# A change to a kernel

A Trainium2 kernel in raw Bass. Each change is traced through the code before it is run; then its result is given, and at the end why.

## The inputs

From the reference program:

~~~python
D_MODEL = 1024
BATCH = 1
SEQ = 256
DEPTH = 2
GRID_W = 64
CTX_LEN = 256
N_HEADS = 8
N_KV_HEADS = 2
HEAD_DIM = 64
GROUP = N_HEADS // N_KV_HEADS
ATTN_W = N_HEADS * HEAD_DIM
KV_W = N_KV_HEADS * HEAD_DIM
CONV_W = D_MODEL // 2
CONV_K = 3
WINDOW = 128
BLOCK = 128
D_FF = 2816
ROPE_THETA = 10000.0
EPS = 1e-6
N_MOD = 9
NEG_INF = -1e30
PROJ_SIZES = (ATTN_W, KV_W, KV_W, CONV_W, CONV_W, CONV_W, D_MODEL, D_MODEL)
PROJ_W = ATTN_W + 2 * KV_W + 3 * CONV_W + 2 * D_MODEL
kernel_name = 'hybrid_dit_gqa_sink_shortconv_macaron'
_drawn_inputs = setup_inputs
def setup_inputs(seed: int = 0) -> dict:
    key = jax.random.key(seed)
    ks = jax.random.split(key, 20)
    def nrm(k, shape, scale):
        return jax.random.normal(k, shape, jnp.float32) * scale
    return {
        'x': nrm(ks[0], (BATCH, SEQ, D_MODEL), 1.0),
        'c': nrm(ks[1], (BATCH, D_MODEL), 1.0),
        'ctx': nrm(ks[2], (BATCH, CTX_LEN, D_MODEL), 1.0),
        'c_ctx': nrm(ks[3], (D_MODEL,), 1.0),
        'w_ada': nrm(ks[4], (DEPTH, D_MODEL, N_MOD * D_MODEL), 0.5 * D_MODEL ** -0.5),
        'b_ada': nrm(ks[5], (DEPTH, N_MOD * D_MODEL), 0.02),
        'norm_w': 1.0 + nrm(ks[6], (DEPTH, 3, D_MODEL), 0.02),
        'ffn1_wi': nrm(ks[7], (DEPTH, D_MODEL, 2 * D_FF), D_MODEL ** -0.5),
        'ffn1_wo': nrm(ks[8], (DEPTH, D_FF, D_MODEL), D_FF ** -0.5),
        'w_in': nrm(ks[9], (DEPTH, D_MODEL, PROJ_W), D_MODEL ** -0.5),
        'conv_w': nrm(ks[10], (DEPTH, CONV_K, CONV_W), CONV_K ** -0.5),
        'sink': nrm(ks[11], (DEPTH, N_HEADS), 0.5),
        'w_oa': nrm(ks[12], (DEPTH, ATTN_W, D_MODEL), ATTN_W ** -0.5),
        'w_ob': nrm(ks[13], (DEPTH, CONV_W, D_MODEL), CONV_W ** -0.5),
        'w_out': nrm(ks[14], (DEPTH, D_MODEL, D_MODEL), D_MODEL ** -0.5),
        'ffn2_wi': nrm(ks[15], (DEPTH, D_MODEL, 2 * D_FF), D_MODEL ** -0.5),
        'ffn2_wo': nrm(ks[16], (DEPTH, D_FF, D_MODEL), D_FF ** -0.5),
        'final_norm_w': 1.0 + nrm(ks[17], (D_MODEL,), 0.02),
    }
def setup_inputs(seed=0):
    import zlib
    import numpy as np
    out = dict(_drawn_inputs(seed))
    spreads = {}
    factors = {'ctx': 3.357, 'norm_w': 4.582, 'sink': 8.0, 'final_norm_w': 2.88}
    for name, (base, spread) in spreads.items():
        noise = np.random.default_rng([zlib.crc32(name.encode()), seed]).standard_normal(out[name].shape)
        drawn = base * np.exp(spread * noise) if base else spread * noise
        out[name] = __import__('jax').numpy.asarray(drawn.astype(out[name].dtype))
    for name, factor in factors.items():
        out[name] = (out[name] * factor).astype(out[name].dtype)
    return out
~~~

## The kernel

This version passes the check below. Parts that the changes do not touch are left out, as marked.

~~~python
from contextlib import ExitStack
import numpy as np
import concourse.bass as bass
from concourse import mybir
P = 128
F32 = mybir.dt.float32
F32R = mybir.dt.float32r
ALU = mybir.AluOpType
ACT = mybir.ActivationFunctionType
AX_X = mybir.AxisListType.X
D = 1024
DC = D // P
SEQ = 256
CTX = 256
TOK = SEQ + CTX
DEPTH = 2
NMOD = 9
# ... lines 18 to 23 left out
DFF = 2816
FC = DFF // P
GROUPS = FC // 2
# ... lines 27 to 36 left out
RING = 4
PIECE = 8 * P
V_NORM, V_CONV, V_FIN, V_C = 0, 48, 72, 80
V_BADA = 96
NVEC = V_BADA + DEPTH * NMOD * DC
# ... lines 42 to 57 left out
SHORT_AT = 112
def span(t):
    at = SHORT_AT if t == SEQ else 0
    return slice(at, at + t)
WI_P, WO_P, OA_P, OB_P, OUT_P = 4 * GROUPS, FC, CC, CC, DC
UNITS = ["kv", "q0", "q1", "c0", "u0", "b0", "c1", "u1", "b1"] + [f"g{i}" for i in range(8)]
PROJ_P = 2 * len(UNITS)
ACT_UNITS = [u for u, k in enumerate(UNITS) if k[0] in "qkcg"]
DVE_UNITS = [u for u, k in enumerate(UNITS) if k[0] in "ub"]
def piece_plan():
    first, n, ways = {}, 0, []
    for l in range(DEPTH):
        for name, count in (("wi1", WI_P), ("wo1", WO_P), ("proj", PROJ_P), ("oa", OA_P), ("ob", OB_P),
                            ("out", OUT_P), ("wi2", WI_P), ("wo2", WO_P)):
            first[name, l] = n
            ways += [4 if name == "proj" and 2 <= j < 6 else 2 if name == "oa" else 1 for j in range(count)]
            n += count
    at, loaded = [0] * RING, []
    for j, w in enumerate(ways):
        at[j % RING] += 16 * w
# ... lines 78 to 84 stand in the diff
    return (m + 4) % 8
def build(nc, x, c, ctx, c_ctx, w_ada, b_ada, norm_w, ffn1_wi, ffn1_wo, w_in, conv_w, sink, w_oa, w_ob, w_out,
          ffn2_wi, ffn2_wo, final_norm_w, consts, out):
    stack = ExitStack()
    with stack:
        def sb(name, shape, dt=F32):
            return stack.enter_context(nc.sbuf_tensor(name, shape, dt))
# ... lines 92 to 99 stand in the diff
        T = sb("T", [P, 4, TOK])
        cst = sb("cst", [P, N_CONST])
        VT = sb("VT", [P, NVEC])
        mod = sb("mod", [P, DEPTH * NMOD, DC, 2])
        normA = sb("normA", [P, DC, 2])
        gateH = sb("gateH", [P, DC, 2])
        cact = sb("cact", [P, 2, DC])
        sinkP = sb("sinkP", [P, DEPTH * HEADS])
        sinkN = sb("sinkN", [P, DEPTH * HEADS])
# ... lines 109 to 125 stand in the diff
            with ExitStack() as s:
                def mb(name, shape, dt=F32):
                    return s.enter_context(nc.sbuf_tensor(name, shape, dt))
                QH = mb("QH", [P, 4, TOK], F32R)
                QL = mb("QL", [P, 4, TOK], F32R)
                KH = mb("KH", [P, TOK], F32R)
                KL = mb("KL", [P, TOK], F32R)
                V32 = mb("V32", [P, TOK])
                VH = mb("VH", [P, 4, P], F32R)
                VL = mb("VL", [P, 4, P], F32R)
# ... lines 136 to 140 left out
                with ExitStack() as s2:
                    GB = s2.enter_context(nc.sbuf_tensor("GB", [P, DC, TOK], F32))
# ... lines 143 to 146 left out
            with ExitStack() as s:
                xin = s.enter_context(nc.sbuf_tensor("xin", [P, 4, D], F32))
                vin = s.enter_context(nc.sbuf_tensor("vin", [P, 3, P], F32))
                ada0a = s.enter_context(nc.sbuf_tensor("ada0a", [P, 4, D], F32))
                s.enter_context(nc.sbuf_tensor("around_rows", [P, 9, P], F32))
                ada0b = s.enter_context(nc.sbuf_tensor("ada0b", [P, 8, D], F32))
            with ExitStack() as s:
                yout = s.enter_context(nc.sbuf_tensor("yout", [P, 2, D], F32))
        ps = [stack.enter_context(nc.psum_tensor(f"ps{i}", [P, TOK], F32)) for i in range(8)]
# ... lines 156 to 162 stand in the diff
        lo_done = sem("lo_done")
        w_used = sem("w_used")
        in_vec, in_x, in_c, in_sink = sem("in_vec"), sem("in_x"), sem("in_c"), sem("in_sink")
        ada0_loaded = [sem(f"ada0_loaded{i}") for i in range(4)]
        ada_loaded = [sem(f"ada_loaded{i}") for i in range(4)]
        ada_used = sem("ada_used")
        bank5_zero = sem("bank5_zero")
# ... lines 170 to 175 stand in the diff
        x_ready = sem("x_ready")
        sq_done = sem("sq_done")
        sq_four = sem("sq_four")
        sq_pair = sem("sq_pair")
        mean_mm = sem("mean_mm")
        rms = sem("rms")
        rms_diag = sem("rms_diag")
        rms_row = sem("rms_row")
        hp_done = sem("hp_done")
        h_hi, h_lo = sem("h_hi"), sem("h_lo")
        a_out, g_silu = sem("a_out"), sem("g_silu")
        g_prod, g_hi, g_lo = sem("g_prod"), sem("g_hi"), sem("g_lo")
        acc_mm = sem("acc_mm")
        oa_out, ob_out, ob_sum = sem("oa_out"), sem("ob_out"), sem("ob_sum")
        m_hi, m_lo = sem("m_hi"), sem("m_lo")
        proj_act, proj_dve = sem("proj_act"), sem("proj_dve")
        rope_mm, rope_done, q_hi, q_lo = sem("rope_mm"), sem("rope_done"), sem("q_hi"), sem("q_lo")
        v_T, v_hi, v_lo = sem("v_T"), sem("v_hi"), sem("v_lo")
        y_hi, y_lo = sem("y_hi"), sem("y_lo")
        s_mm, s_max, p_exp, p_norm = sem("s_mm"), sem("s_max"), sem("p_exp"), sem("p_norm")
        pt_mm, pt_hi, pt_lo = sem("pt_mm"), sem("pt_hi"), sem("pt_lo")
        pv_mm, o_hi, o_lo = sem("pv_mm"), sem("o_hi"), sem("o_lo")
        vec_step = sem("vec_step")
        fin_ready, fin_T, fin_out, stored = sem("fin_ready"), sem("fin_T"), sem("fin_out"), sem("stored")
        def wait(eng, s, v):
            if not isinstance(v, int) or v > 0:
                eng.wait_ge(s, v)
        T_AFTER = [TOK, TOK, TOK, TOK, TOK, SEQ, SEQ]
        T_NORM = [TOK, TOK, TOK, TOK, TOK, SEQ, SEQ]
        def halves(t):
            return t // SEQ
        def x_count(r, m):
            n = sum(DC * (1 if q == 0 else halves(T_AFTER[q])) for q in range(r))
            return n + (m + 1) * (1 if r == 0 else halves(T_AFTER[r]))
        def h_count(v, m):
            return sum(DC * halves(T_NORM[q]) for q in range(v)) + (m + 1) * halves(T_NORM[v])
        def h_span(v, hf):
            at = hf * SEQ + (SHORT_AT if T_NORM[v] == SEQ else 0)
# ... lines 214 to 230 left out
        def _(sp):
# ... lines 232 to 266 left out
            def ffn_loads(l, name, wi, wo):
                n0 = FIRST["wi" + name, l]
                def group(i, half):
                    for j in range(2 * half, 2 * half + 2):
                        load_columns(n0, j, wi, half, i * (2 * P) + (j % 2) * DFF, i)
# ... lines 272 to 285 left out
            for l in range(DEPTH):
# ... lines 287 to 289 left out
                for u, kind in enumerate(UNITS[:9]):
                    i = int(kind[1]) if kind != "kv" else 0
                    for kh in range(2):
                        if kind[0] == "q":
                            n = n0 + 2 * u + kh
                            slot_free(n, 0)
                            dst = raw[:, n % RING, :].rearrange("p (k b r d) -> p k b r d", k=4, b=2, r=2)
                            for b in range(2):
                                for r in range(2):
                                    col = Q0 + (2 * i + b + 4 * r) * HD
                                    sp.dma_start(dst[:, :, b, r, :], wv[:, 4 * kh:4 * kh + 4, col:col + HD]
                                                 ).then_inc(loaded[n % RING], 16)
# ... lines 302 to 307 left out
                for b in range(4):
                    n = FIRST["oa", l] + b
                    slot_free(n, 0)
                    for r in range(2):
                        sp.dma_start(raw[r * HD:(r + 1) * HD, n % RING, :],
                                     w_oa[l, (b + 4 * r) * HD:(b + 4 * r + 1) * HD, :]).then_inc(loaded[n % RING], 16)
                for k in range(4):
                    load_rows(FIRST["ob", l], k, w_ob[l], k)
                for k in range(DC):
                    load_rows(FIRST["out", l], k, w_out[l], k)
                ffn_loads(l, "2", ffn2_wi[l], ffn2_wo[l])
            for tb in range(2):
                sp.wait_ge(fin_out, 2 * tb + 2)
                sp.dma_start(out[0, tb * P:(tb + 1) * P, :], yout[:, tb, :]).then_inc(stored, 16)
# ... lines 322 to 337 stand in the diff
                    if i < 2:
                        pool.wait_ge(sq_done, DC * v + k + 1)
                    else:
                        pool.wait_ge(sq_four, 3 * v + 2)
# ... lines 342 to 361 stand in the diff
            mm = nc.tensor.matmul
            def triple(dst, wa, wb, ra, rb, start, stop, group_check=True):
                kw = {} if group_check else {"skip_group_check": True}
# ... lines 365 to 399 stand in the diff
                pe.wait_ge(lo_done, i * 4 + (n0 + j + 1))
                for k in range(4):
                    if k == 2 and midway is not None:
                        midway()
                    kk = 4 * kh + k
                    ws = [slice(k * 2 * P + b * P, k * 2 * P + (b + 1) * P) for b in range(2)]
                    if v is not None:
                        pe.wait_ge(h_hi, h_count(v, kk))
                        for b, w in enumerate(ws):
                            mm(ps[banks + b][:, 0:t], wH[:, s, w], hH[:, kk, cs], start=(kk == 0), stop=False,
                               skip_group_check=True)
                            mm(ps[banks + b][:, 0:t], wL[:, s, w], hH[:, kk, cs], start=False, stop=False,
                               skip_group_check=True)
                        pe.wait_ge(h_lo, h_count(v, kk))
                        for b, w in enumerate(ws):
                            last = mm(ps[banks + b][:, 0:t], wH[:, s, w], hL[:, kk, cs], start=False,
                                      stop=(kk == DC - 1), skip_group_check=True)
                        continue
                    for b, w in enumerate(ws):
                        last = triple(ps[banks + b][:, 0:t], wH[:, s, w], wL[:, s, w], hH[:, kk, cs], hL[:, kk, cs],
                                      kk == 0, kk == DC - 1, False)
                last.then_inc(w_used, 1)
            def rows_piece(n0, j, k, ra, rb, t, start, stop, i=0, bank_wait=None):
                s = (n0 + j) % RING
                pe.wait_ge(lo_done, i * 4 + (n0 + j + 1))
                for m in range(DC):
                    if bank_wait is not None:
                        bank_wait(m)
                    last = triple(ps[bank_of(m)][:, 0:t], wH[:, s, m * P:(m + 1) * P], wL[:, s, m * P:(m + 1) * P],
# ... lines 429 to 433 left out
                last.then_inc(w_used, 1)
            def last_rows(n0, k, ra, rb, t):
                pe.wait_ge(lo_done, n0 + k + 2)
                for m in range(DC):
                    for kk in (k, k + 1):
                        s = (n0 + kk) % RING
                        ws = slice(m * P, (m + 1) * P)
                        last = triple(ps[bank_of(m)][:, 0:t], wH[:, s, ws], wL[:, s, ws], ra[:, kk, span(t)], rb[:, kk, span(t)],
                                      False, kk == k + 1, False)
                    if m < DC - 1:
                        last.then_inc(acc_mm, 1)
                last.then_inc(w_used, 2)
            def keep_busy(n):
                for _ in range(n):
                    mm(ps[7][:, 0:P], ident, cst[:, 0:P], start=True, stop=True, skip_group_check=True)
            def mean_squares(v):
                t = T_NORM[v]
                wait(pe, x_ready, x_count(v, 0))
                for i, m in enumerate(SUM_TILES):
                    if v > 0 and i == 2:
                        keep_busy(BUSY[0])
                    if i == 0:
                        pe.wait_ge(sq_four, 3 * (v + 1))
                    else:
                        pe.wait_ge(sq_pair, 2 * v + i)
                    for tb in range(t // P):
# ... lines 460 to 466 stand in the diff
                for hf in range(halves(t)):
                    cs = slice(hf * SEQ, (hf + 1) * SEQ)
# ... lines 469 to 475 stand in the diff
                spread_roots(v)
            def ffn(f, v):
# ... lines 478 to 484 stand in the diff
                        wait(pe, x_ready, x_count(v, DC - 1))
                    else:
                        pe.wait_ge(a_out, i * 2 + 2 * GROUPS * f)
                    for j in range(4):
                        if j == 1 and not (static and i == 0):
# ... lines 490 to 525 stand in the diff
                    if m == 6:
                        pe.wait_ge(g_silu, 2 * GROUPS * (f + 1))
                pe.wait_ge(g_lo, 2 * GROUPS * (f + 1) - 2)
                for j in range(RING):
                    rows_piece(n0, j, j, GH, GL, t, j == 0, False, bank_wait=bank_wait if j == 0 else None)
                with pe.Fori(1, FC // RING) as i:
                    for j in range(RING):
                        rows_piece(n0, j, i * RING + j, GH, GL, t, False, False, i)
                pe.wait_ge(g_lo, 2 * GROUPS * (f + 1))
                last_rows(n0, FC - 2, GH, GL, t)
            def rope(l, bi):
# ... lines 537 to 540 left out
                mm(ps[4 + o % 2][:, 0:SEQ], rotM, T[:, min(bi, 3), 0:SEQ], start=True, stop=True).then_inc(rope_mm, 1)
# ... lines 542 to 548 left out
            def scores(l, s):
# ... lines 550 to 554 left out
                for j in range(tiles(l)):
                    if s > 0:
                        pe.wait_ge(pt_lo, tile_count(l, s - 1, j))
                    for q in range(2 if j == 2 else 1):
# ... lines 559 to 561 left out
                        dst = ps[4 + j][:, 0:TOK] if j < 2 else ps[6][:, q * CTX:(q + 1) * CTX]
                        last = triple(dst, QH[rows, b, qs], QL[rows, b, qs], KH[rows, keys], KL[rows, keys], True, True)
                    last.then_inc(s_mm, 1)
            def transpose_probs(l, s):
                for j in range(tiles(l)):
                    pe.wait_ge(p_norm, tile_count(l, s, j))
                    for q in range(4):
                        src = T[:, j, q * P:(q + 1) * P] if j < 2 else \
                            T[:, 2, (q % 2) * CTX + (q // 2) * P:(q % 2) * CTX + (q // 2 + 1) * P]
                        last = nc.tensor.transpose(ps[4 + j][:, q * P:(q + 1) * P], src, ident)
                    last.then_inc(pt_mm, 1)
            def weigh_values(l, s):
# ... lines 574 to 576 left out
                for kb in range(4):
                    ks = slice(kb * P, (kb + 1) * P)
                    last = triple(ps[7][:, 0:SEQ].rearrange("p (t q) -> p t q", t=2), VH[:, kb, :], VL[:, kb, :],
                                  PTH[:, 0:2, ks], PTL[:, 0:2, ks], kb == 0, kb == 3)
                if l == 0:
                    for kb in range(2):
                        ks = slice(kb * CTX, (kb + 1) * CTX)
                        last = triple(ps[7][:, SEQ:TOK], VH[:, 2 + kb, :], VL[:, 2 + kb, :],
                                      PTH[:, 2, ks], PTL[:, 2, ks], kb == 0, kb == 1)
                last.then_inc(pv_mm, 1)
            def mixers(l):
                v = 3 * l + 1
                t = TOK if l == 0 else SEQ
                n0 = FIRST["proj", l]
                pe.wait_ge(x_ready, x_count(v, DC - 1))
# ... lines 592 to 597 stand in the diff
                            last = nc.tensor.transpose(ps[6][:, tb * P:(tb + 1) * P], V32[:, tb * P:(tb + 1) * P],
                                                       ident)
                        last.then_inc(v_T, 1)
                    if h in (5, 7):
                        rope(l, h - 5)
                        rope(l, h - 4)
                    s, stage = divmod(h - HEAD0, 3)
# ... lines 605 to 617 left out
                for k in range(4):
                    rows_piece(FIRST["oa", l] + k, 0, k, QH, QL, t, k == 0, k == 3, bank_wait=oa_bank if k == 0 else None)
# ... lines 620 to 635 left out
            for l in range(DEPTH):
                last = nc.tensor.transpose(ps[6][:, 96 + 72 * l:96 + 72 * (l + 1)], vin[0:72, 1 + l, :],
# ... lines 638 to 640 left out
            for m in range(DC):
                if m >= 4:
                    pe.wait_ge(x_ready, m - 3)
                for tb in range(4):
                    last = nc.tensor.transpose(ps[m % 4][:, tb * P:(tb + 1) * P], xin[:, tb, m * P:(m + 1) * P], ident)
# ... lines 646 to 667 left out
        def _(act):
# ... lines 669 to 701 left out
            def silu_evac(f, t, i):
                static = isinstance(i, int)
# ... lines 704 to 707 left out
                for b in range(2):
                    act.wait_ge(g_prod, i * 2 + (2 * GROUPS * f + b + 1))
                    if static:
                        dst = GH[:, 2 * i + b, span(t)]
                    else:
                        dst = GH[:, bass.ds(i * 2 + b, 1), span(t)].rearrange("p a t -> p (a t)")
                    av(dst, T[:, 2 + b, 0:t], ACT.Copy).then_inc(g_hi, 1)
            def ffn_act(f, v):
# ... lines 716 to 723 left out
                def group(i):
                    hi(n0, 2, i)
                    hi(n0, 3, i)
                    silu_evac(f, t, i - 1)
                    hi(n0, 4, i)
                    hi(n0, 5, i)
                    value_evac(i)
# ... lines 731 to 840 left out
            for l in range(DEPTH):
# ... lines 842 to 847 left out
                shift_act(3 * l + 2, FIRST["wi2", l])
# ... lines 849 to 851 left out
        def _(dve):
            tt, ts, stt = nc.vector.tensor_tensor, nc.vector.tensor_scalar, nc.vector.scalar_tensor_tensor
            steps = [0]
            def mark(ins):
                steps[0] += 1
                ins.then_inc(vec_step, 1)
            def settle():
                dve.wait_ge(vec_step, steps[0])
            def lo(n0, j=0, i=0):
                s = (n0 + j) % RING
                if n0 + j >= PIECES and isinstance(i, int):
# ... lines 863 to 886 stand in the diff
                    add_pair(v, 4)
                add_pair(v, 6)
                dve.wait_ge(rms, v + 1)
                nb = 2 * t // P
                mark(nc.vector.reciprocal(root[:, 1, 0:nb], root[:, 0, 0:nb]))
                settle()
# ... lines 893 to 901 stand in the diff
                                                                                 ).broadcast_to([P, nk, 2]),
                         ALU.add, ALU.mult))
                settle()
            def final_scale():
                t = T_NORM[6]
                dve.wait_ge(rms_row, sum(T_NORM) // SEQ)
                for m in range(DC):
                    if m >= 2:
                        dve.wait_ge(fin_T, 2 * (m - 1))
                    stt(T[:, m % 2, 0:t], X[:, m, 0:t], VT[:, V_FIN + m:V_FIN + m + 1], ps[4][:, 0:t],
                        ALU.mult, ALU.mult).then_inc(fin_ready, 1)
            def scale_dve(v, n0):
                t = T_NORM[v]
                mi = 9 * (v // 3) + 3 * (v % 3)
                dve.wait_ge(rms_row, sum(T_NORM[:v + 1]) // SEQ)
                def scaled(m):
                    for hf in range(halves(t)):
                        cs = slice(hf * SEQ, (hf + 1) * SEQ)
                        stt(T[:, m % 2, cs], X[:, m, cs], normA[:, m, hf:hf + 1], ps[4][:, cs],
                            ALU.mult, ALU.mult).then_inc(hp_done, 1)
                def low(m):
                    for hf in range(halves(t)):
                        cs = slice(hf * SEQ, (hf + 1) * SEQ)
                        dve.wait_ge(h_hi, h_count(v, m) - halves(t) + hf + 1)
                        stt(hL[:, m, h_span(v, hf)], T[:, m % 2, cs], mod[:, mi, m, hf:hf + 1],
                            hH[:, m, h_span(v, hf)].bitcast(F32),
                            ALU.add, ALU.subtract).then_inc(h_lo, 1)
                scaled(0)
                for m in range(DC):
                    if v == 0 and m == 1:
                        lo(1)
                    if v == 0 and m == 3:
# ... lines 934 to 939 stand in the diff
                            dve.wait_ge(h_lo, h_count(v, m - 1))
# ... lines 941 to 946 stand in the diff
                        lo(n0 + 3)
            def add_pair(v, m):
                t = T_NORM[v]
                dve.wait_ge(sq_done, DC * v + m + 2)
                tt(squares[m][:, 0:t], squares[m][:, 0:t], squares[m + 1][:, 0:t], ALU.add).then_inc(sq_pair, 1)
            def residual(r):
# ... lines 953 to 959 stand in the diff
                    wait_chunk(dve, l, ("wo1", "out", "wo2")[q], m)
                    for hf in range(halves(t)):
                        cs = slice(hf * SEQ, (hf + 1) * SEQ)
                        stt(X[:, m, cs], ps[bank_of(m)][:, cs], gateH[:, m, hf:hf + 1], X[:, m, cs],
                            ALU.mult, ALU.add).then_inc(x_ready, 1)
                    if m == 6:
                        add_pair(r, 4)
            def product(f, t, i):
                for b in range(2):
                    dve.wait_ge(g_silu, i * 2 + (2 * GROUPS * f + b + 1))
                    dve.wait_ge(a_out, i * 2 + (2 * GROUPS * f + b + 1))
                    tt(T[:, 2 + b, 0:t], T[:, 2 + b, 0:t], T[:, b, 0:t], ALU.mult).then_inc(g_prod, 1)
                for b in range(2):
                    dve.wait_ge(g_hi, i * 2 + (2 * GROUPS * f + b + 1))
                    if isinstance(i, int):
                        high, low = GH[:, 2 * i + b, span(t)], GL[:, 2 * i + b, span(t)]
                    else:
                        high = GH[:, bass.ds(i * 2 + b, 1), span(t)].rearrange("p a t -> p (a t)")
                        low = GL[:, bass.ds(i * 2 + b, 1), span(t)].rearrange("p a t -> p (a t)")
                    tt(low, T[:, 2 + b, 0:t], high.bitcast(F32), ALU.subtract).then_inc(g_lo, 1)
            def ffn_dve(f, v):
# ... lines 981 to 1018 stand in the diff
                t = TOK if l == 0 else SEQ
                for bi in bis:
                    o = (bi + 1) % 5
                    dve.wait_ge(rope_mm, 5 * l + o + 1)
                    w = T[:, min(bi, 3), 0:SEQ]
                    mark(tt(ropeT[:, bi % 2, :], ps[4 + o % 2][:, 0:SEQ], sinT, ALU.mult))
                    mark(tt(w, w, cosT, ALU.mult))
                    settle()
                    tt(w, w, ropeT[:, bi % 2, :], ALU.add).then_inc(rope_done, 1)
                for bi in bis:
                    dve.wait_ge(q_hi, 5 * l + (bi + 1) % 5 + 1)
                    if bi < 4:
                        tt(QL[:, bi, 0:t], T[:, bi, 0:t], QH[:, bi, 0:t].bitcast(F32), ALU.subtract).then_inc(q_lo, 1)
                    else:
                        tt(KL[:], T[:, 3, :], KH[:].bitcast(F32), ALU.subtract).then_inc(q_lo, 1)
            def conv_taps(l, pair):
                segs = 2 if l == 0 else 1
                for k in range(CONV_K):
                    for b in range(2):
                        tap = VT[:, V_CONV + (l * CONV_K + k) * CC + 2 * pair + b:][:, 0:1]
                        src = cU[:, b, 0:segs, k:k + SEQ]
                        dst = cY[:, b, 0:segs * SEQ].rearrange("p (s t) -> p s t", s=segs)
# ... lines 1041 to 1050 left out
            def mixers_dve(l):
# ... lines 1052 to 1071 left out
                def maxima(s):
# ... lines 1073 to 1076 left out
                    for j in range(tiles(l)):
                        if j == 2:
                            dve.wait_ge(s_mm, tile_count(l, s, 2))
                            nq, src = 2, ps[6][:].rearrange("p (q k) -> p q k", q=2)
                        else:
                            if j == 0:
                                settle()
                            nq, src = 1, ps[4 + j][:]
# ... lines 1085 to 1149 left out
                def branch_sum(m):
                    dve.wait_ge(ob_out, 8 * l + m + 1)
                    tt(GB[:, m, 0:t], GB[:, m, 0:t], GA[:, m, 0:t], ALU.add).then_inc(ob_sum, 1)
# ... lines 1153 to 1163 left out
                lo(FIRST["out", l] + 2)
                branch_sum(1)
                for m in range(1, DC):
                    if m + 1 < DC:
                        branch_sum(m + 1)
                    branch_low(m)
                    if m == 3:
                        lo(FIRST["out", l] + 3)
# ... lines 1172 to 1177 stand in the diff
            for m in range(DC):
                dve.wait_ge(x_T, m + 1)
                nc.vector.tensor_copy(X[:, m, :], ps[m % 4][:]).then_inc(x_ready, 1)
            roots_dve(0)
            dve.wait_ge(in_sink, 16)
            mark(ts(sinkN[:], sinkP[:], -1.0, None, ALU.mult))
            dve.wait_ge(vec_out, 1)
            lo(0)
            rows_evac(0)
            ada_evac(0)
            scale_vector(0, 1, slice(0, 4))
            for l in range(DEPTH):
                if l > 0:
                    scale_vector(3 * l)
                scale_dve(3 * l, FIRST["wi1", l])
# ... lines 1193 to 1199 left out
                if l == 0:
                    dve.wait_ge(x_ready, x_count(2, DC - 1))
                    nc.vector.memset(ps[5][:], 0.0).then_inc(bank5_zero, 1)
# ... lines 1203 to 1229 left out
~~~

## The check

Each version is built for the chip and then run in the instruction-level simulator with its race detector on. The run must end, and the outputs must be finite and agree with the reference within bounds. A version can fail by a data race, a semaphore race, a deadlock, NaN or inf, wrong values, a read of memory that it has not written, or a refusal by the build. The simulator fills memory that was never written with NaN and refuses most reads of bytes that still belong to an earlier tile.

## Change 1, to the kernel above

~~~diff
--- before.py
+++ after.py
@@ -78,7 +78,15 @@
         loaded.append(at[j % RING])
     return first, loaded, n
 FIRST, LOADED, PIECES = piece_plan()
-ADA_IN_FFN = {0: (2, 7, 1), 1: (9, 9, 0)}
+ADA_BATCHES = ((0, "wi", 2, 4), (0, "wo", 6, 2), (1, "wi", 8, 4), (1, "wo", 12, 2), (2, "wi", 14, 4))
+def ada_batch(f, which):
+    return next((b for b, (g, w, _, _) in enumerate(ADA_BATCHES) if (g, w) == (f, which)), None)
+def ada_before(b):
+    return sum(count for _, _, _, count in ADA_BATCHES[:b])
+def ada_ready(u):
+    if u < 2:
+        return 2
+    return 2 * (2 + next(b for b, (_, _, first, count) in enumerate(ADA_BATCHES) if first <= u < first + count))
 HEAD0 = 8
 STEP_HEAD = [b + 4 * r for b in range(4) for r in range(2)]
 def bank_of(m):
@@ -92,8 +100,12 @@
         def sem(name):
             return stack.enter_context(nc.semaphore(name))
         X = sb("X", [P, DC, TOK])
-        hH = sb("hH", [P, DC, TOK], F32R)
-        hL = sb("hL", [P, DC, TOK], F32R)
+        with ExitStack() as r:
+            hH = r.enter_context(nc.sbuf_tensor("hH", [P, DC, TOK], F32R))
+            hL = r.enter_context(nc.sbuf_tensor("hL", [P, DC, TOK], F32R))
+        adaW = sb("adaW", [P, 4, D])
+        acc2 = sb("acc2", [P, 2, D])
+        sb("low_back", [P, 2, D])
         raw = sb("raw", [P, RING, PIECE])
         wH = sb("wH", [P, RING, PIECE], F32R)
         wL = sb("wL", [P, RING, PIECE], F32R)
@@ -109,17 +121,20 @@
         epsT = sb("epsT", [P, 1])
         root = sb("root", [P, 2, 8])
         stat = sb("stat", [P, 6, 4])
-        sb("to_row", [P, 112])
+        oneh = sb("oneh", [P, 16])
+        sb("to_row", [P, 96])
         with ExitStack() as r:
-            adaA = r.enter_context(nc.sbuf_tensor("adaA", [P, 2, D], F32))
+            acc = r.enter_context(nc.sbuf_tensor("acc", [P, 2, D], F32))
             with ExitStack() as s:
                 GH = s.enter_context(nc.sbuf_tensor("GH", [P, FC, TOK], F32R))
                 GL = s.enter_context(nc.sbuf_tensor("GL", [P, FC, TOK], F32R))
             with ExitStack() as s:
-                s.enter_context(nc.sbuf_tensor("hidden_front", [P, FC - 4, TOK], F32))
+                s.enter_context(nc.sbuf_tensor("products_front", [P, FC - 6, TOK], F32))
+                adaA = s.enter_context(nc.sbuf_tensor("adaA", [P, D], F32))
                 rowS = s.enter_context(nc.sbuf_tensor("rowS", [P, TOK], F32))
-                s.enter_context(nc.sbuf_tensor("hidden_mid", [P, 3 + FC - 4, TOK], F32))
-                adaB = s.enter_context(nc.sbuf_tensor("adaB", [P, 2, D], F32))
+                adaB = s.enter_context(nc.sbuf_tensor("adaB", [P, D], F32))
+                s.enter_context(nc.sbuf_tensor("products_mid", [P, 1 + FC - 4, TOK], F32))
+                adaC = s.enter_context(nc.sbuf_tensor("adaC", [P, 2, D], F32))
             with ExitStack() as s:
                 s.enter_context(nc.sbuf_tensor("before_squares", [P, 36, TOK], F32))
                 sqT = s.enter_context(nc.sbuf_tensor("sqT", [P, 4, TOK], F32))
@@ -156,7 +171,8 @@
         cosT, sinT = cst[:, 0:SEQ], cst[:, SEQ:2 * SEQ]
         o = 2 * SEQ
         ada0 = [ada0a[:, k] for k in range(4)] + [ada0b[:, k] for k in range(8)] + [xin[:, k] for k in range(4)]
-        ada = [adaA[:, 0], adaA[:, 1], adaB[:, 0], adaB[:, 1]]
+        ada_wi = [adaA[:], adaB[:], adaC[:, 0], adaC[:, 1]]
+        ada_wo = [adaW[:, k] for k in range(4)]
         rotM, ident, meanM, mask0, mask1 = (cst[:, o + j * P:o + (j + 1) * P] for j in range(5))
         loaded = [sem(f"loaded{i}") for i in range(RING)]
         hi_done = sem("hi_done")
@@ -170,6 +186,9 @@
         row_out = sem("row_out")
         ada_T = sem("ada_T")
         ada_part = sem("ada_part")
+        acc_step = sem("acc_step")
+        ada_red = sem("ada_red")
+        oneh_set = sem("oneh_set")
         ada_out = sem("ada_out")
         vec_T, vec_out, c_silu = sem("vec_T"), sem("vec_out"), sem("c_silu")
         x_T = sem("x_T")
@@ -322,16 +341,23 @@
             sp.wait_ge(stored, 32)
         @block.gpsimd
         def _(pool):
-            def load_ada(mi, k, base, i=None):
-                l, j = mi
-                need = 4 * base + k // 2 - 1
-                if i is None:
-                    wait(pool, ada_used, need)
-                    src = w_ada[l, k * P:(k + 1) * P, j * D:(j + 1) * D]
+            def load_ada(b):
+                f, which, first, count = ADA_BATCHES[b]
+                name = "12"[f % 2]
+                if b == 0:
+                    pool.wait_ge(ada_used, 8)
+                elif which == "wi":
+                    pool.wait_ge(w_used, FIRST["wi" + name, f // 2])
                 else:
-                    pool.wait_ge(ada_used, i * 4 + need)
-                    src = w_ada[l, k * P:(k + 1) * P, bass.ds(i * D + j * D, D)]
-                pool.dma_start(ada[k % 4], src).then_inc(ada_loaded[k % 4], 16)
+                    pool.wait_ge(w_used, FIRST["wo" + name, f // 2])
+                for u in range(count):
+                    l, j = divmod(first + u, NMOD)
+                    for k in range(DC):
+                        n = DC * (ada_before(b) + u) + k
+                        if n >= 4:
+                            pool.wait_ge(acc_step, 2 * (n - 4) + 2)
+                        pool.dma_start((ada_wi if which == "wi" else ada_wo)[k % 4],
+                                       w_ada[l, k * P:(k + 1) * P, j * D:(j + 1) * D]).then_inc(ada_loaded[k % 4], 16)
             def add_squares(v):
                 t = T_NORM[v]
                 for i, (m, k) in enumerate(((0, 1), (2, 3), (0, 2))):
@@ -342,20 +368,15 @@
                     nc.gpsimd.tensor_tensor(squares[m][:, 0:t], squares[m][:, 0:t], squares[k][:, 0:t], ALU.add
                                             ).then_inc(sq_four, 1)
             add_squares(0)
-            pool.wait_ge(ada_used, 8)
-            for k in range(4):
-                pool.dma_start(ada[k], w_ada[0, k * P:(k + 1) * P, 2 * D:3 * D]).then_inc(ada_loaded[k], 16)
-            for k in range(4, DC):
-                load_ada((0, 2), k, 2)
-            with pool.Fori(1, 7) as i:
-                for k in range(DC):
-                    load_ada((0, 2), k, 2, i)
+            load_ada(0)
+            load_ada(1)
             add_squares(1)
             add_squares(2)
-            with pool.Fori(0, NMOD) as i:
-                for k in range(DC):
-                    load_ada((1, 0), k, 9, i)
-            for v in range(3, 7):
+            load_ada(2)
+            load_ada(3)
+            add_squares(3)
+            load_ada(4)
+            for v in range(4, 7):
                 add_squares(v)
         @block.tensor
         def _(pe):
@@ -365,35 +386,34 @@
                 mm(dst, wa, ra, start=start, stop=False, **kw)
                 mm(dst, wa, rb, start=False, stop=False, **kw)
                 return mm(dst, wb, ra, start=False, stop=stop, **kw)
-            def ada_pair(p, base, i=None):
-                first = i is None and base < 2
+            def ada_pair(p, base):
                 for k in (2 * p, 2 * p + 1):
-                    if first:
-                        pe.wait_ge(ada0_loaded[2 * base + k // 4], 32)
-                        continue
-                    count = 16 * (2 * (base - 2) + k // 4 + 1)
-                    pe.wait_ge(ada_loaded[k % 4], count if i is None else i * 32 + count)
+                    pe.wait_ge(ada0_loaded[2 * base + k // 4], 32)
                 if p == 0:
-                    if i is None:
-                        wait(pe, row_out, base)
-                    else:
-                        pe.wait_ge(row_out, i + base)
+                    wait(pe, row_out, base)
                 for k in (2 * p, 2 * p + 1):
-                    src = ada0[8 * base + k] if first else ada[k % 4]
                     for h in range(2):
                         g = 2 * (k % 2) + h
-                        last = mm(ps[5][32 * g:32 * g + 2, :], cact[:, :, k], src[:, h * TOK:(h + 1) * TOK],
+                        last = mm(ps[5][32 * g:32 * g + 2, :], cact[:, :, k], ada0[8 * base + k][:, h * TOK:(h + 1) * TOK],
                                   start=(p == 0), stop=(p == 3), skip_group_check=True)
                 last.then_inc(ada_used, 1)
-            def ada_turn(base, i=None):
-                pe.wait_ge(row_out, base + 1 if i is None else i + (base + 1))
-                if i is None:
-                    wait(pe, ada_out, base)
-                else:
-                    pe.wait_ge(ada_out, i + base)
+            def ada_turn(n):
+                pe.wait_ge(row_out, n + 1)
+                wait(pe, ada_out, n if n < 2 else 2 * n - 2)
                 for q in range(4):
                     last = nc.tensor.transpose(ps[6][:, q * P:(q + 1) * P], rowS[:, q * P:(q + 1) * P], ident)
                 last.then_inc(ada_T, 1)
+            def ada_reduce(src, steps, at, start=False):
+                pe.wait_ge(acc_step, steps)
+                for v in range(2):
+                    for h in range(2):
+                        g = 2 * v + h
+                        last = mm(ps[5][32 * g:32 * g + 4, :], oneh[:, at:at + 4],
+                                  src[:, v, h * TOK:(h + 1) * TOK], start=start, stop=True, skip_group_check=True)
+                last.then_inc(ada_red, 1)
+            def ada_reduce_late(b):
+                for u in range(2):
+                    ada_reduce(acc[:] if u == 0 else acc2[:], 2 * DC * (ada_before(b) + u + 1), 3 - u, start=(u == 0))
             def columns_piece(n0, j, banks, kh, t, i=0, v=None, midway=None, cs=None):
                 cs = slice(0, t) if cs is None else cs
                 s = (n0 + j) % RING
@@ -460,7 +480,10 @@
                         last = mm(ps[4][:, 2 * tb:2 * tb + 2], squares[m][:, tb * P:(tb + 1) * P], meanM[:, 0:2],
                                   start=(i == 0 and tb == 0), stop=(m == SUM_TILES[-1]), skip_group_check=True)
                 last.then_inc(mean_mm, 1)
-                if v > 0:
+                if v in (1, 3):
+                    wait(pe, x_ready, x_count(v, 2))
+                    ada_reduce_late(v)
+                elif v > 0:
                     keep_busy(BUSY[1])
             def spread_roots(v):
                 t = T_NORM[v]
@@ -469,7 +492,9 @@
                     pe.wait_ge(rms_diag, sum(T_NORM[:v]) // P + 2 * (hf + 1))
                     mm(ps[4][:, cs], meanM, T[:, 2, cs], start=True, stop=True, skip_group_check=True
                        ).then_inc(rms_row, 1)
-                if v < 6:
+                if v in (1, 3):
+                    ada_turn(2 + v)
+                elif v < 6:
                     keep_busy(BUSY[2])
             def norm_pe(v):
                 mean_squares(v)
@@ -478,7 +503,7 @@
                 l, name = f // 2, "12"[f % 2]
                 t = T_NORM[v]
                 n0 = FIRST["wi" + name, l]
-                def group(i, ada_base=None, turn_base=None):
+                def group(i, turn=None):
                     static = isinstance(i, int)
                     first = static and n0 == i == 0
                     if static and i == 0:
@@ -490,36 +515,28 @@
                             pe.wait_ge(g_silu, i * 2 + 2 * GROUPS * f)
                         columns_piece(n0, j, 2 * (j % 2), j // 2, t, i, v if static and i == 0 and j in (0, 2) else None,
                                       (lambda: ada_turn(1)) if first and j == 1 else None, span(t))
-                        if ada_base is not None:
-                            if static:
-                                ada_pair(j, ada_base + i)
-                            else:
-                                ada_pair(j, ada_base, i)
-                        if turn_base is not None and j == 0:
-                            if static:
-                                ada_turn(turn_base + i - 1)
-                            else:
-                                ada_turn(turn_base - 1, i)
+                        if turn is not None and j == 1:
+                            ada_turn(turn)
                         if first and j == 0:
                             for p in range(4):
                                 ada_pair(p, 1)
-                ada0, count, g0 = ADA_IN_FFN.get(f, (None, 0, 0))
-                if g0:
-                    group(0)
-                if count:
-                    pe.wait_ge(bank5_zero, f + 1)
-                    group(g0, ada0 - g0)
-                    with pe.Fori(g0 + 1, g0 + count) as i:
-                        group(i, ada0 - g0, ada0 - g0)
-                    group(g0 + count, None, ada0 - g0)
+                b = ada_batch(f, "wi")
+                group(0)
+                if b is None:
+                    with pe.Fori(1, GROUPS) as i:
+                        group(i)
                 else:
-                    group(0)
-                if g0 + count + 1 < GROUPS:
-                    with pe.Fori(g0 + count + 1, GROUPS) as i:
-                        group(i)
+                    pe.wait_ge(oneh_set, 1)
+                    pe.wait_ge(bank5_zero, f + 2)
+                    for p in range(4):
+                        group(2 * p + 1)
+                        group(2 * p + 2)
+                        ada_reduce(acc[:], 2 * DC * (ada_before(b) + p + 1), 3 - p, start=(p == 0))
+                    group(GROUPS - 2, 2 + b)
+                    group(GROUPS - 1)
                 n0 = FIRST["wo" + name, l]
-                if count:
-                    pe.wait_ge(ada_out, ada0 + count)
+                if b is not None:
+                    pe.wait_ge(ada_out, 2 * (b + 2))
                 def bank_wait(m):
                     if m == 4:
                         pe.wait_ge(a_out, 2 * GROUPS * (f + 1))
@@ -592,6 +609,8 @@
                 for h in range(PROJ_P):
                     u, kh = h // 2, h % 2
                     if h == 3:
+                        if l == 0:
+                            pe.wait_ge(ada_out, ada_ready(7))
                         rope(l, 4)
                         pe.wait_ge(proj_act, 26 * l + 2)
                         for tb in range(4):
@@ -863,24 +882,44 @@
                     return
                 dve.wait_ge(hi_done, i * 4 + (n0 + j + 1))
                 tt(wL[:, s, :], raw[:, s, :], wH[:, s, :].bitcast(F32), ALU.subtract).then_inc(lo_done, 1)
-            def rows_evac(base, i=None):
-                dve.wait_ge(ada_used, 4 * (base + 1) if i is None else i * 4 + 4 * (base + 1))
-                if i is not None or base > 0:
-                    dve.wait_ge(ada_T, base if i is None else i + base)
+            def rows_evac(base):
+                dve.wait_ge(ada_used, 4 * (base + 1))
+                if base > 0:
+                    dve.wait_ge(ada_T, base)
                 nc.vector.tensor_copy(rowS[:], ps[5][:]).then_inc(row_out, 1)
-            def ada_evac(base, i=None):
-                dve.wait_ge(ada_T, base + 1 if i is None else i + (base + 1))
-                if i is None:
-                    dst = mod[:, 0:2, 4 * base:4 * base + 4]
-                    bias = VT[:, V_BADA:V_BADA + 2 * DC].rearrange("p (j k) -> p j k", j=2)[:, :, 4 * base:4 * base + 4]
-                else:
-                    dst = mod[:, bass.ds(i + base, 1)].rearrange("p a (h q) v -> p (a h) q v", h=2)
-                    bias = VT[:, bass.ds(i * DC + (V_BADA + base * DC), DC)].rearrange("p (h q) -> p h q", h=2)
+            def ada_evac(base):
+                dve.wait_ge(ada_T, base + 1)
+                dst = mod[:, 0:2, 4 * base:4 * base + 4]
+                bias = VT[:, V_BADA:V_BADA + 2 * DC].rearrange("p (j k) -> p j k", j=2)[:, :, 4 * base:4 * base + 4]
                 part = ps[6][:].rearrange("p (q e h r) -> p h q e r", q=4, e=2, h=2)
                 bias = bias.unsqueeze(3).broadcast_to([P, 2, 4, 2])
                 tt(dst, part[:, :, :, 0, 0:2], bias, ALU.add).then_inc(ada_part, 1)
-                dve.wait_ge(ada_part, base + 1 if i is None else i + (base + 1))
+                dve.wait_ge(ada_part, base + 1)
                 tt(dst, part[:, :, :, 1, 0:2], dst, ALU.add).then_inc(ada_out, 1)
+            def batch_rows(b):
+                dve.wait_ge(ada_red, ada_before(b + 1))
+                dve.wait_ge(ada_T, 2 + b)
+                nc.vector.tensor_copy(rowS[:], ps[5][:]).then_inc(row_out, 1)
+            def batch_evac(b):
+                _, _, first, count = ADA_BATCHES[b]
+                dve.wait_ge(ada_T, 3 + b)
+                part = ps[6][:].rearrange("p (q v h u) -> p v u h q", q=4, v=2, h=2)
+                at = V_BADA + DC * first
+                bias = VT[:, at:at + DC * count].rearrange("p (u h q) -> p u h q", u=count, h=2)
+                for v in range(2):
+                    dst = mod[:, first:first + count, :, v].rearrange("p u (h q) -> p u h q", h=2)
+                    tt(dst, part[:, v, 0:count], bias, ALU.add).then_inc(ada_out, 1)
+            def ada_tile(dst, src, n, reduced):
+                k = n % DC
+                dve.wait_ge(ada_loaded[k % 4], 16 * (n // 4 + 1))
+                if k == 0:
+                    wait(dve, ada_red, reduced)
+                for v in range(2):
+                    if k == 0:
+                        ts(dst[:, v, :], src, cact[:, v, k:k + 1], None, ALU.mult).then_inc(acc_step, 1)
+                    else:
+                        dve.wait_ge(acc_step, 2 * n - 1 + v)
+                        stt(dst[:, v, :], src, cact[:, v, k:k + 1], dst[:, v, :], ALU.mult, ALU.add).then_inc(acc_step, 1)
             def roots_dve(v):
                 t = T_NORM[v]
                 if v == 0:
@@ -893,9 +932,11 @@
                 for tb in range(t // P):
                     ts(T[:, 2, tb * P:(tb + 1) * P], ident, root[:, 1, 2 * tb:2 * tb + 1], float(D),
                        ALU.mult, ALU.mult).then_inc(rms_diag, 1)
+                if v in (1, 3):
+                    batch_rows(v)
             def scale_vector(v, need=None, ks=slice(0, DC)):
                 mi = 9 * (v // 3) + 3 * (v % 3)
-                dve.wait_ge(ada_out, mi + 2 if need is None else need)
+                dve.wait_ge(ada_out, ada_ready(mi + 1) if need is None else need)
                 nk = ks.stop - ks.start
                 mark(stt(normA[:, ks], mod[:, mi + 1, ks], 1.0,
                          VT[:, V_NORM + v * DC + ks.start:V_NORM + v * DC + ks.stop].unsqueeze(2
@@ -934,6 +975,7 @@
                         low(m)
                         rows_evac(1)
                         ada_evac(1)
+                        nc.vector.memset(ps[5][:], 0.0).then_inc(bank5_zero, 1)
                         scale_vector(0, 2, slice(4, DC))
                     if m + 1 < DC:
                         if m >= 1:
@@ -941,6 +983,10 @@
                         scaled(m + 1)
                     if v > 0 or m != 3:
                         low(m)
+                    if v in (1, 3) and m == 2:
+                        batch_evac(v)
+                        if v == 3:
+                            nc.vector.memset(ps[5][:], 0.0).then_inc(bank5_zero, 1)
                     if m == 3:
                         lo(n0 + 2)
                     if m == 6:
@@ -953,7 +999,7 @@
                 t = T_AFTER[r]
                 l, q = (r - 1) // 3, (r - 1) % 3
                 mi = 9 * l + 3 * q + 2
-                dve.wait_ge(ada_out, mi + 1)
+                dve.wait_ge(ada_out, ada_ready(mi))
                 mark(ts(gateH[:], mod[:, mi], 0.5, None, ALU.mult))
                 settle()
                 for m in range(DC):
@@ -981,38 +1027,51 @@
                 l, name = f // 2, "12"[f % 2]
                 t = T_NORM[v]
                 n0 = FIRST["wi" + name, l]
-                def group(i, ada0=None):
-                    if ada0 is not None:
-                        rows_evac(ada0 - 1, i)
+                b = ada_batch(f, "wi")
+                def tile(j):
+                    if j is not None:
+                        ada_tile(acc, ada_wi[j % 4], DC * ada_before(b) + j, ada_before(b) + j // DC)
+                def group(i, j=None):
                     lo(n0, 2, i)
+                    tile(j)
                     lo(n0, 3, i)
+                    tile(None if j is None else j + 1)
                     product(f, t, i - 1)
-                    if ada0 is not None:
-                        ada_evac(ada0 - 1, i)
                     lo(n0, 4, i)
+                    tile(None if j is None else j + 2)
                     lo(n0, 5, i)
+                    tile(None if j is None else j + 3)
                 lo(n0, 4)
                 lo(n0, 5)
-                ada0, count, g0 = ADA_IN_FFN.get(f, (None, 0, 0))
-                if g0:
-                    group(1)
-                if count:
-                    with dve.Fori(g0 + 1, g0 + count + 1) as i:
-                        group(i, ada0 - g0)
-                if g0 + count + 1 < GROUPS - 1:
-                    with dve.Fori(g0 + count + 1, GROUPS - 1) as i:
+                if b is None:
+                    with dve.Fori(1, GROUPS - 1) as i:
                         group(i)
+                else:
+                    for u in range(4):
+                        group(2 * u + 1, DC * u)
+                        group(2 * u + 2, DC * u + 4)
+                    batch_rows(b)
+                    group(GROUPS - 2)
                 i = GROUPS - 1
                 lo(n0 + 4 * i + 2)
                 lo(n0 + 4 * i + 3)
                 product(f, t, i - 1)
+                if b is not None:
+                    batch_evac(b)
                 lo(n0 + 4 * i + 4)
                 lo(n0 + 4 * i + 5)
                 product(f, t, i)
                 n0 = FIRST["wo" + name, l]
-                with dve.Fori(0, FC // RING) as i:
-                    for j in range(RING):
-                        lo(n0, 2 + j, i)
+                b = ada_batch(f, "wo")
+                if b is None:
+                    with dve.Fori(0, FC // RING) as i:
+                        for j in range(RING):
+                            lo(n0, 2 + j, i)
+                else:
+                    for j in range(FC // RING * RING):
+                        lo(n0 + 2 + j)
+                        if j < 2 * DC:
+                            ada_tile(acc if j < DC else acc2, ada_wo[j % 4], DC * ada_before(b) + j, ada_before(b))
                 for j in range(FC // RING * RING, FC):
                     lo(n0 + 2 + j)
             def rope_dve(l, bis):
@@ -1172,6 +1231,9 @@
                 for n in range(FIRST["out", l] + 4, FIRST["out", l] + DC + 2):
                     lo(n)
             nc.vector.memset(ps[5][:], 0.0).then_inc(bank5_zero, 1)
+            mark(nc.vector.memset(oneh[:], 0.0))
+            settle()
+            nc.vector.memset(oneh[:, 3:4], 1.0).then_inc(oneh_set, 1)
             dve.wait_ge(vec_T, 1)
             nc.vector.tensor_copy(VT[:], ps[6][:, 0:NVEC]).then_inc(vec_out, 1)
             mark(nc.vector.memset(epsT[:], EPS))
~~~

### Trace

1. Hunks in order.
- `ADA_BATCHES` and its helpers replace `ADA_IN_FFN`.
- `adaW` and `acc2` overlay `hH`/`hL`.
- `oneh` takes 16 words of `to_row`.
- `acc` takes the place of the old `adaA`. `adaA`, `adaB`, `adaC` and `rowS` lie over `GH`/`GL`.
- New semaphores are `acc_step`, `ada_red` and `oneh_set`.
- Pool gets `load_ada(b)`.
- PE gets `ada_reduce`, `ada_reduce_late` and new turns on banks 5 and 6.
- DVE gets `batch_rows`, `batch_evac`, `ada_tile` and two more bank 5 memsets, which makes four.
- The `ada_out` waits in `residual`, `mixers` and, where no count is passed, `scale_vector` go through `ada_ready`.

2. Are all modulation units produced? Units 0 and 1 keep the old path. The batches cover 2–5, 6–7, 8–11, 12–13 and 14–17, so all 18 are covered. `ada_out` is 2 after the start and gains 2 per batch, reaching 4, 6, 8, 10, 12. `ada_ready` returns exactly `2 * (2 + b)`.

3. Does each consumer come after its batch?
- `scale_vector`: v=1 asks unit 4 (4), v=2 unit 7 (6), v=3 unit 10 (8), v=4 unit 13 (10), v=5 unit 16 (12).
- `residual`: units 2, 5, 8, 11, 14, 17 ask 4, 4, 8, 8, 12, 12.
- On the DVE queue, batch 0 is evacuated in FFN 0, batch 1 in `scale_dve(1)`, batch 2 in FFN 1, batch 3 in `scale_dve(3)` and batch 4 in FFN 2. Each precedes its consumer.

4. Overlay arithmetic, in units of TOK words.
- `hH` and `hL` are 8 each. `adaW` is 8 (all of `hH`), `acc2` is 4 (`hL` chunks 0–3) and `low_back` is 4.
- In the product area: 16 + 2 + 1 + 2 + 19 + 4 = 44, equal to `GH` plus `GL`. So `adaA` is `GH` 16–17, `rowS` 18, `adaB` 19–20 and `adaC` is `GL` 18–21.
- `sqT` sits at 36–39, `GL` 14–17, clear of `adaC`.
- `oneh` plus `to_row` is still 112.

5. Could a first load hit live startup data? `xin` takes 0–8, `vin` up to 8.75, `ada0a` up to 16.75, `ada0b` 19–35. `adaA` touches the tail of `ada0a`, and `adaB` touches `ada0b`. Batch 0 starts with `pool.wait_ge(ada_used, 8)`, which is both startup units complete. That closes it.

6. Loads and tiles. Tile n waits for `ada_loaded[k % 4]` at `16 * (n // 4 + 1)`. Load n waits `acc_step` ≥ `2 * (n - 4) + 2`.
- Trip n=0 loads freely, and the tile waits 16.
- n=4 loads after `acc_step` 2, which is tile 0's second update, and the tile waits 32.
- The last, n=127, waits 248 and 512.

One load per semaphore is in flight, so no other increment can meet a wait. For the read-modify-write, `dve.wait_ge(acc_step, 2 * n - 1 + v)` is the previous tile's same v. The Trainium skill says DVE's drain does not make a same-engine read-after-write safe; this wait does.

7. When may `acc` be overwritten? At `k == 0` the tile waits `ada_red`. For a wi batch, unit p needs `ada_before(b) + p`, so the preceding unit is reduced. For a wo batch both units need only the earlier batches, since they use `acc` and `acc2`. PE waits `2 * DC * (ada_before(b) + p + 1)`: 16 for the first unit, 64 for the fourth, 80 and 96 for batch 1.

8. Can DVE and PE lock each other in FFN 0? DVE groups 1 and 2 run tiles 0–7 and split pieces 6–13. PE groups 1 and 2 need pieces 4–11, then reduce on `acc_step` 16. DVE group 3 stops at tile 8 on `ada_red` 1, and nothing PE needs before that reduce is behind the stop: product(1) is in DVE group 2. At the end `batch_rows(0)` needs `ada_red` 4, after PE group 8, whose pieces (up to 35) DVE group 8 has split. PE group 9 then turns on `row_out` 3. `batch_evac` comes after product(9). No cycle.

9. Are the overlaid buffers overwritten early by products? `GH` 16–17 is written by `silu_evac(8)`, after `g_prod` of product(8), which DVE runs in group 9. That is behind `batch_rows`, whose `ada_red` wait covers every tile read. `GH` 18 needs `g_prod` of product(9), which needs activations from PE's later pieces of group 9, after the `rowS` transpose at j=1. The skill states that matmuls complete in program order. Closed.

10. Is the one-hot reduction right? `oneh` has its one in column 3. The slice starting at 3−p places it in output row p, widths inside columns 0–6. Rows 32g..32g+3 are four separate quadrants. The skill says `first_mm` clears the bank on the written quadrants only, and later writes add where the bit is set; p=0 starts, p=1..3 add one row plus zeros. `part` with `(q v h u)` selects row 64v+32h+u, chunk 4h+q, matching `dst` and `bias`. There is one PSUM input.

11. Is `ps[5]` clean? `bank5_zero` is 1 at start, 2 after `ada_evac(1)`, 3 after residual 2 in layer 0, 4 in `scale_dve(3)`. FFNs 0, 1, 2 wait 2, 3, 4. The late batches leave old residual sums in other rows. These are finite and their transposed columns are not read by `batch_evac`.

12. Late batches. PE waits `x_count(v, 2)`, covering banks 5 (m=1) and 6 (m=2). Then `batch_rows` precedes any `low`, so `acc2` is reduced before `hL` is rewritten. Pool loads `adaW` only after `w_used` reaches the first wo piece, when all readers of `hH` are done. In layer 0, `pe.wait_ge(ada_out, ada_ready(7))` waits 6 before `rope` and the V transposes reuse banks 5 and 6. In layer 1, FFN 2's `bank5_zero` 4 follows `batch_evac(3)`.

13. Do the omitted mixer buffers touch `rowS` before its turn? Those lines are left out. DVE passes `batch_evac(1)` first, and projection results follow the turn on PE.

14. Pool order: loads 0 and 1, squares 1 and 2, loads 2 and 3, squares 3, load 4. Each load's consumers run before the following squares are needed.

15. No fault was met. The riskiest new access is `acc2` over `hL`, closed by the `ada_red` wait in `batch_rows`. Residual risk is in omitted lines. The forecast is a pass.

Verdict before the run: it passes the check (chance of passing: 82 in 100).

### Result

The version passed the check. It also gave the right result on a Trainium2 chip.

## Why change 1 passed

A near version failed with a data race:

~~~text
RaceCondition: Single-core race (core 0)
WRITE(acc) without proper synchronization with prior op READ(acc) which is PE instruction #386, but this WRITE is only synchronized with PE instructions through #361.
Prior Instruction I-1537 :  PE Matmult wait:S[acc_step]>=16 out=[dt.float32@ps5_set:[[512, 4], [1, 512]]] in=[dt.float32@acc_set:[[2048, 128], [1, 512]], dt.float32@oneh_set+3:[[16, 128], [1, 4]]] start_tensor_calc=True stop_tensor_calc=True tile_size=(128, 32) tile_position=(0, 0) 
[cut]
~~~

From that version to this one (the hunks that bear on the fault; one other is left out):

~~~diff
--- before.py
+++ after.py
@@ -910,22 +910,14 @@
                     dst = mod[:, first:first + count, :, v].rearrange("p u (h q) -> p u h q", h=2)
                     tt(dst, part[:, v, 0:count], bias, ALU.add).then_inc(ada_out, 1)
-            def ada_tile(dst, src, k, n, p=None):
-                def at(value):
-                    return value if p is None else p * (2 * DC) + value
-                load = 16 * (n // 4 + 1)
-                dve.wait_ge(ada_loaded[k % 4], load if p is None else p * 32 + load)
+            def ada_tile(dst, src, n, reduced):
+                k = n % DC
+                dve.wait_ge(ada_loaded[k % 4], 16 * (n // 4 + 1))
                 if k == 0:
-                    before = n // DC
-                    if dst is not acc:
-                        before -= 1
-                    if p is not None:
-                        dve.wait_ge(ada_red, p + before) if before else None
-                    else:
-                        wait(dve, ada_red, before)
+                    wait(dve, ada_red, reduced)
                 for v in range(2):
                     if k == 0:
                         ts(dst[:, v, :], src, cact[:, v, k:k + 1], None, ALU.mult).then_inc(acc_step, 1)
                     else:
-                        dve.wait_ge(acc_step, at(2 * n - 1 + v))
+                        dve.wait_ge(acc_step, 2 * n - 1 + v)
                         stt(dst[:, v, :], src, cact[:, v, k:k + 1], dst[:, v, :], ALU.mult, ALU.add).then_inc(acc_step, 1)
             def roots_dve(v):
@@ -1037,17 +1029,17 @@
                 n0 = FIRST["wi" + name, l]
                 b = ada_batch(f, "wi")
-                def tile(k, p):
-                    if p is not None:
-                        ada_tile(acc, ada_wi[k % 4], k, DC * ada_before(b) + k, p)
-                def group(i, k=0, p=None):
+                def tile(j):
+                    if j is not None:
+                        ada_tile(acc, ada_wi[j % 4], DC * ada_before(b) + j, ada_before(b) + j // DC)
+                def group(i, j=None):
                     lo(n0, 2, i)
-                    tile(k, p)
+                    tile(j)
                     lo(n0, 3, i)
-                    tile(k + 1, p)
+                    tile(None if j is None else j + 1)
                     product(f, t, i - 1)
                     lo(n0, 4, i)
-                    tile(k + 2, p)
+                    tile(None if j is None else j + 2)
                     lo(n0, 5, i)
-                    tile(k + 3, p)
+                    tile(None if j is None else j + 3)
                 lo(n0, 4)
                 lo(n0, 5)
@@ -1056,7 +1048,7 @@
                         group(i)
                 else:
-                    with dve.Fori(0, 4) as p:
-                        group(p * 2 + 1, 0, p)
-                        group(p * 2 + 2, 4, p)
+                    for u in range(4):
+                        group(2 * u + 1, DC * u)
+                        group(2 * u + 2, DC * u + 4)
                     batch_rows(b)
                     group(GROUPS - 2)
~~~

The riskiest reuse is `acc`. Four units of a wi batch accumulate in it in turn, and the first tile of each unit rewrites it with a plain `ts` while PE may still be reading the previous unit in `ada_reduce`. Only `wait(dve, ada_red, reduced)` orders this. The calls pass `ada_before(b) + j // DC`, so in batch 0 the tiles j = 0, 8, 16, 24 wait for 0, 1, 2, 3 finished reductions.

The near version rolled the units into `dve.Fori(0, 4)`. Its Python-time `before = n // DC` was then 0 on every trip of batch 0, and `dve.wait_ge(ada_red, p + before) if before else None` emitted no wait at all, although p reaches 3 at run time. So in trip p = 1 the `ts` could overwrite `acc` under the first reduction. The message names exactly that: WRITE(acc) against a PE matmul reading `acc_set` with `wait:S[acc_step]>=16`, which is `2 * DC * 1`, the first unit of batch 0. The write was ordered only through PE #361, while the reader is #386.

The rule comes from the code and the message: a rewrite of a buffer that another engine reads needs a wait that covers its reader's completion. The unrolled loop makes the count an integer again, so the skip in `wait` for zero applies only to the very first unit.

The trace in hindsight. Step 7 decided it: the `k == 0` wait on `ada_red`, "unit p needs `ada_before(b) + p`", is the line whose absence raced in the near version. Step 8 follows the same wait at "tile 8 on `ada_red` 1" and shows that it causes no deadlock.

The recounts hold: 248 and 512 for load 127, PE waits 16, 64, 80 and 96, overlay total 44.

Step 15 named `acc2` over `hL` as the riskiest access; the near version broke on `acc`, which step 7 had closed. Step 13 rested on left-out mixer lines; the pass settles that doubt for the simulator, and the right result on the chip agrees.

To carry over. When one accumulator is reused for several units, check that every rewrite waits on the previous unit's reader. In a rolled loop, check whether a Python test on the constant part of a wait value drops the wait while the register part is nonzero.
